# A change to a kernel

A Trainium2 kernel in raw Bass. Each change is traced through the code before it is run; then its result is given, and at the end why.

## The inputs

From the reference program:

~~~python
D_MODEL = 1024
BATCH = 1
SEQ = 128
DEPTH = 2
DEC_BATCH = 1
DEC_SEQ = 512
PAST_LEN = 128
GRID_W = 64
HEAD_DIM = 64
ATT_HEADS = 8
ATT_KV = 2
ATT_GROUP = ATT_HEADS // ATT_KV
WIN_HEADS = 8
WIN_KV = 2
WIN_GROUP = WIN_HEADS // WIN_KV
WINDOW = 128
Q_BLOCK = 128
ML_HEADS = 4
ML_DK = 64
ML_DV = 128
ML_CHUNK = 128
BRANCH_W = 512
N_BRANCH = 3
ROPE_THETA = 10000.0
AXIS_DIM = HEAD_DIM // 2
LN_EPS = 1e-6
RMS_EPS = 1e-6
F32 = jnp.float32
SPLIT_SIZES = (
    ATT_HEADS * HEAD_DIM, ATT_KV * HEAD_DIM, ATT_KV * HEAD_DIM, BRANCH_W,
    ML_HEADS * ML_DK, ML_HEADS * ML_DK, ML_HEADS * ML_DV, ML_HEADS * ML_DV,
    4 * ML_HEADS, BRANCH_W,
    WIN_HEADS * HEAD_DIM, WIN_KV * HEAD_DIM, WIN_KV * HEAD_DIM, BRANCH_W,
    N_BRANCH * D_MODEL,
)
N_IN = sum(SPLIT_SIZES)
kernel_name = 'hybrid_diffusion_prefix_trunk'
_drawn_inputs = setup_inputs
def setup_inputs(seed: int = 0) -> dict:
    key = jax.random.key(seed)
    ks = jax.random.split(key, 21)
    D = D_MODEL
    beta = (8.0 * DEPTH) ** -0.25
    def nrm(k, shape, scale=1.0):
        return jax.random.normal(k, shape, F32) * scale
    gate_bias_base = jnp.array([0.0, 3.0, 0.0, 3.0], F32)[None, :, None]
    return {
        'x_prompt': nrm(ks[0], (BATCH, SEQ, D)),
        'x_sample': nrm(ks[1], (DEC_BATCH, DEC_SEQ, D)),
        'cache_attn_k': nrm(ks[2], (DEC_BATCH, DEPTH, ATT_KV, PAST_LEN, HEAD_DIM)),
        'cache_attn_v': nrm(ks[3], (DEC_BATCH, DEPTH, ATT_KV, PAST_LEN, HEAD_DIM)),
        'cache_win_k': nrm(ks[4], (DEC_BATCH, DEPTH, WIN_KV, PAST_LEN, HEAD_DIM)),
        'cache_win_v': nrm(ks[5], (DEC_BATCH, DEPTH, WIN_KV, PAST_LEN, HEAD_DIM)),
        'state_mlstm_C': nrm(ks[6], (DEC_BATCH, DEPTH, 2, ML_HEADS, ML_DV, ML_DK), 0.1),
        'state_mlstm_n': nrm(ks[7], (DEC_BATCH, DEPTH, 2, ML_HEADS, ML_DK), 0.3),
        'state_mlstm_m': nrm(ks[8], (DEC_BATCH, DEPTH, 2, ML_HEADS)),
        'c': nrm(ks[9], (DEC_BATCH, D)),
        'c_ctx': nrm(ks[10], (D,)),
        'w_mod': nrm(ks[11], (DEPTH, D, 3 * D), 0.5 * D ** -0.5),
        'b_mod': nrm(ks[12], (DEPTH, 3 * D), 0.02),
        'w_in': nrm(ks[13], (DEPTH, D, N_IN), D ** -0.5),
        'qk_gain': 1.0 + nrm(ks[14], (DEPTH, 2, HEAD_DIM), 0.02),
        'sink_logit': nrm(ks[15], (DEPTH, WIN_KV, WIN_GROUP), 0.5),
        'mlstm_gate_bias': gate_bias_base + nrm(ks[16], (DEPTH, 4, ML_HEADS), 0.1),
        'w_branch': nrm(ks[17], (DEPTH, N_BRANCH, BRANCH_W, D), BRANCH_W ** -0.5),
        'w_out': nrm(ks[18], (DEPTH, D, D), beta * D ** -0.5),
        'ln_gain': 1.0 + nrm(ks[19], (DEPTH, D), 0.02),
        'ln_bias': nrm(ks[20], (DEPTH, D), 0.02),
    }
def setup_inputs(seed=0):
    import zlib
    import numpy as np
    out = dict(_drawn_inputs(seed))
    spreads = {}
    factors = {'cache_attn_k': 8.0,
     'cache_attn_v': 8.0,
     'cache_win_k': 8.0,
     'cache_win_v': 8.0,
     'state_mlstm_C': 8.0,
     'state_mlstm_n': 7.556,
     'state_mlstm_m': 7.739,
     'qk_gain': 2.736,
     'sink_logit': 64.0}
    for name, (base, spread) in spreads.items():
        noise = np.random.default_rng([zlib.crc32(name.encode()), seed]).standard_normal(out[name].shape)
        drawn = base * np.exp(spread * noise) if base else spread * noise
        out[name] = jnp.asarray(drawn.astype(out[name].dtype))
    for name, factor in factors.items():
        out[name] = (out[name] * factor).astype(out[name].dtype)
    return out
~~~

## The kernel

This version passes the check below. Parts that the changes do not touch are left out, as marked.

~~~python
from contextlib import ExitStack
import concourse.bass as bass
from concourse import mybir
F32 = mybir.dt.float32
F32R = mybir.dt.float32r
BF16 = mybir.dt.bfloat16
ALU = mybir.AluOpType
ACT = mybir.ActivationFunctionType
AX = mybir.AxisListType
P = 128
DEPTH = 2
D = 1024
KD = D // P
LT = 4
T = LT + 1
TOK = T * P
# ... lines 17 to 31 left out
BRANCH = {"A": 0, "B": 1, "C": 2}
MERGE_ORDER = ("A", "C", "B")
CHUNKS = [(0, 0), (1, 3), (0, 1), (1, 2), (0, 2), (1, 1), (0, 3), (1, 0), (0, LT), (1, LT)]
ROW0 = (0, 32)
GR = 36
# ... lines 37 to 51 left out
PV_AFTER = {"A": PT_AFTER + 4, "C": PT_AFTER + 5}
# ... lines 53 to 63 left out
class Pieces:
    def __init__(self):
# ... lines 66 to 68 left out
        self.last = {}
# ... lines 70 to 75 left out
        self.before = {}
        self.holder = {}
        self.turn = 0
    def add(self, layer, key, matrix, blocks, *columns, slots=None, of=None, by_act=False, last=T - 1):
        self.first[layer, key] = len(self.items)
        self.chunk[key] = blocks // 2
        for i, k in enumerate(range(0, blocks, 2)):
            p = len(self.items)
            same = [q for q in range(p) if (self.items[q][0] == "mod") == (matrix == "mod")]
            self.inner.append(sum(q not in self.last for q in same) if matrix != "mod" else len(same))
# ... lines 86 to 99 left out
        if matrix != "mod":
            self.last[len(self.items) - 1] = (layer, (*key, last))
class PsumPlan:
    def __init__(self):
        self.count = [0] * 8
        self.last = [None] * 8
# ... lines 106 to 108 left out
    def take(self, key, *banks):
        key = (self.layer, key)
        before = sorted({self.last[b] for b in banks if self.last[b]})
        lead = banks[0]
        self.count[lead] += 1
        for b in banks:
            self.last[b] = (lead, self.count[lead])
        self.use[key] = (lead, self.count[lead], before)
    def roll(self, key):
        self.take(key, self.rolling % 8)
        self.rolling += 1
    def roll_pair(self, key):
        self.rolling += self.rolling % 8 == 7
        self.take(key, self.rolling % 8, self.rolling % 8 + 1)
# ... lines 123 to 127 left out
KV_SLOTS = ("T1", "T2", "A1", "A2")
Q_SLOTS = ("M1", "M2", "w0", "w1")
Z_SLOTS = ("T1", "T2", "w0", "w1")
Z_STEPS = [(c, i) for two in ((0, 1), (2, 3)) for part in ((0, 1), (2, 3)) for c in two for i in part]
Z_BANKS = (0, 2, 0, 6)
def z_turns(l, br):
    if (l, br) == (1, "A"):
        return {3: ("qT", 0, 4), 5: ("qT", 1, 6), 8: ("kT", 0, 4), 9: ("kT", 1, 5), 10: ("kT", 2, 2),
                11: ("kT", 3, 3), 12: ("kT", 4, 2), 13: ("kT", 5, 3), 14: ("qT", 2, 4), 15: ("qT", 3, 4)}
    return {2: ("kT", 0, 4), 3: ("kT", 1, 5), 4: ("kT", 2, 6), 5: ("kT", 3, 7), 6: ("kT", 4, 4),
            7: ("kT", 5, 5), 8: ("qT", 0, 4), 10: ("qT", 1, 2), 13: ("qT", 2, 2), 15: ("qT", 3, 4)}
OUT_FIRST = (0, 1, 2)
def out_calls(l):
    if l == 0:
        return [(hf, OUT_FIRST) for hf in range(2)] + [(hf, (3, 4)) for hf in range(2)]
    return [(hf, OUT_FIRST) for hf in range(2)] + [(hf, (t,)) for t in (3, 4) for hf in range(2)]
def plan_program():
    pieces, psum = Pieces(), PsumPlan()
    for l in range(DEPTH):
        psum.layer = l
        plan_layer(l, pieces, psum)
    return pieces, psum
def late_modulation(l, psum, s):
    n = s - MOD_FROM
    if n >= 0 and n % 4 == 0 and n // 4 < len(LATE_CHUNKS[l]):
        psum.take(("gmod", n // 4), 6 + n // 4 % 2)
    n = s - MOD_FROM - 5
    if n >= 0 and n % 4 == 0 and n // 4 < len(LATE_CHUNKS[l]) and LATE_CHUNKS[l][n // 4][1] < 4:
        psum.take(("gmodT", n // 4), 6 + n // 4 % 2)
def plan_layer(l, pieces, psum):
    def add(*a, **k):
        pieces.add(l, *a, **k)
    kv_columns = [(base + NH * HD, 2 * KV * HD) for base in (COL_A, COL_C)]
    if l == 0:
        add(("kv",), "in", KD, *kv_columns)
        add(("A", "q"), "in", KD, (COL_A, HALF))
        for half in range(2):
            if half == 0:
                psum.take(("mod", 0), 5)
                for k in range(4):
                    psum.take(("xT", k), k)
                psum.take(("xTc", 0), 4)
                psum.take(("mod", 1), 6)
            else:
                psum.take(("mod", 2), 5)
                psum.take(("mod", 3), 6)
            for n in (2 * half, 2 * half + 1):
                psum.take(("modT", n), 5 + n % 2)
            if half == 1:
                for k in range(4, 8):
                    if k == 4:
                        psum.take(("xTc", 1), 7)
                    psum.take(("xT", k), 5 + k % 2)
            if half == 0:
                for t in range(T):
                    psum.take(("kv", t), t)
        for t in range(T):
            psum.roll(("A", "q", t))
    else:
        add(("kv",), "in", KD, *kv_columns, slots=KV_SLOTS, by_act=True)
        add(("A", "q"), "in", KD, (COL_A, HALF), slots=Q_SLOTS, by_act=True)
        for t in range(T):
            if t == 0:
                psum.take(("xT", 0), 4, 5)
            psum.take(("kv", t), 6 - 4 * (t % 2))
            if t + 1 < T:
                psum.take(("xT", t + 1), *((0, 1) if t % 2 == 0 else (4, 5)))
            psum.take(("A", "q", t), 7 - 4 * (t % 2))
        psum.rolling = 1
    for br in MERGE_ORDER:
        if br != "B":
            base = COL_A if br == "A" else COL_C
            for name, col in (("q", 0), ("z", NH * HD + 2 * KV * HD)):
                if (br, name) == ("A", "q"):
                    continue
                z = name == "z"
                add((br, name), "in", KD, (base + col, HALF), slots=Z_SLOTS if z else None,
                    by_act=z and br == "A", last=3 if z else T - 1)
                if not z:
                    for t in range(T):
# ... lines 208 to 218 stand in the diff
                    add(("gmod", ll, c), "mod", KD, (c * HALF, HALF), of=ll)
            for s in range(STEPS[br]):
                if s < NL:
                    psum.take((br, "S", s), *((2 * (s % 2), 2 * (s % 2) + 1) if br == "A" else (s % 3,)))
                if s == 1:
                    psum.take((br, "qT", LT), *((6, 7) if br == "A" else (4, 5)))
                if s == NL:
                    psum.take((br, "Sctx"), *((0, 1) if br == "A" else (6, 7)))
                p = s - PT_AFTER
                if 0 <= p < NL:
                    psum.take((br, "PT", p), (4 if br == "A" else 3) + p % 2)
                    if br == "A" and p % 4 == 0:
                        psum.take((br, "P5", p // 4), 6)
                if br == "C":
                    late_modulation(l, psum, s)
                v = s - PV_AFTER[br]
                if 0 <= v < NL and v % (2 * LT) == 0:
                    psum.take((br, "O", v // (2 * LT)), 7 if br == "A" else 5)
        else:
            for name, col in (("qk", 0), ("gates", None), ("v", 512), ("T", None), ("o", 1024)):
                if name == "gates":
                    psum.roll(("B", "gates", 0))
                    psum.roll(("B", "gates", 1))
                elif name == "T":
                    for t in range(T):
                        psum.roll(("B", "qkT", t))
                    psum.roll(("B", "C0T"))
                else:
# ... lines 247 to 254 stand in the diff
                if n < T:
                    psum.take(("B", "z", n), n)
                for item in slot:
                    psum.take(("B", *item), 5 + items % 3)
                    items += 1
# ... lines 260 to 268 stand in the diff
            add((br, "G", hf), "in", KD, (COL_G + i * D + hf * HALF, HALF))
            add((br, "BR", hf), ("branch", i), BW // P, (hf * HALF, HALF))
            for name in ("G", "BR"):
                for t in range(T):
                    psum.roll((br, name, hf, t))
                if br != "B" and (name, hf) == ("G", 0):
                    keys = [(br, "PTctx", 0), (br, "PTctx", 1), (br, "Octx")]
                    for key in keys:
                        psum.roll(key)
                    if br == "C":
                        for i in range(4):
                            psum.take(("gate", i), psum.use[l, keys[i % 3]][0])
                if (br, name, hf) == ("B", "G", 0):
                    for c in range(T):
                        psum.take(("B", "yT", c), 1 + c % 3)
    for t in range(T):
        if t < 3:
            psum.roll_pair(("mT", t))
    for hf in range(2):
        add(("out", hf), "out", KD, (hf * HALF, HALF), slots=OUT_SLOTS[hf])
    for n, (hf, tiles) in enumerate(out_calls(l)):
        for t in tiles:
            if (l, hf, t) == (DEPTH - 1, 1, LT):
                psum.roll(("out", 1, LT, 0))
                psum.roll(("out", 1, LT, 1))
            else:
                psum.roll(("out", hf, t))
        if n == 0:
            for t in (3, 4):
                psum.roll_pair(("mT", t))
def trunk_kernel(nc, x_prompt, x_sample, cache_attn_k, cache_attn_v, cache_win_k, cache_win_v,
                 state_C, state_n, state_m, c, c_ctx, w_mod, b_mod, w_in, qk_gain, sink_logit,
                 gate_bias, w_branch, w_out, ln_gain, ln_bias, consts,
                 y_prompt, y_sample, new_attn_k, new_attn_v, new_win_k, new_win_v,
                 new_C, new_n, new_m):
    pieces, psum = plan_program()
    NP = len(pieces.items)
    ctx = ExitStack()
    with ctx:
        ctx.enter_context(nc.allow_non_contiguous_dma(reason="states and columns of a few elements"))
        place = [0]
        base = nc.sbuf_base + (-nc.sbuf_base) % 64
        def at(name, shape, dt, offset):
            return nc.alloc_sbuf_tensor_at(name, shape, dt, offset=base + offset)
        def fixed(name, shape, dt, size=4):
            n = size
            for s in shape[1:]:
                n *= s
            n += -n % 32
            where = place[0]
            place[0] += n
            return at(name, shape, dt, where)
        def sem(name):
            return ctx.enter_context(nc.semaphore(name))
        act_T = fixed("act_T", [P, 2, KD, TOK], F32R)
        y_at = place[0]
        place[0] += 2 * 4 * TOK * 4
        wsp = fixed("wsp", [P, 2, 2, 2, HALF], F32R)
        merged_at = place[0]
        merged = fixed("merged", [P, T, D], F32)
        raw = fixed("raw", [P, 3, 2, HALF], F32)
        gate_at = place[0]
        gate_bc = fixed("gate_bc", [P, 2, D], F32)
        kv2 = at("kv2", [P, T, 2, KV * HD], F32, gate_at)
        ident = fixed("ident", [P, P], F32)
        rope = fixed("rope", [P, 2, LT, HD], F32)
        masks = fixed("masks", [P, 5, P], BF16, 2)
        ones = fixed("ones", [P, P], F32)
        cached = fixed("cached", [P, 2, 2, KV * HD], F32)
        C0 = fixed("C0", [P, 2, MH, HD], F32)
        n0 = fixed("n0", [P, 2, 2], F32)
        gains = fixed("gains", [P, 2, HD], F32)
        sink = fixed("sink", [P, 2, NH], F32)
        modc = fixed("modc", [P, 2 * KD, 2], F32)
        csil = fixed("csil", [P, KD, 32], F32)
        mrow = fixed("mrow", [P, 2, P], F32)
        bmod = fixed("bmod", [P, P], F32)
        gwraw = fixed("gwraw", [P, KD, 4 * MH], F32)
        gbias = fixed("gbias", [P, 1], F32)
        mcol = fixed("mcol", [P, 8], F32)
# ... lines 349 to 376 left out
        wcb = fixed("wcb", [P, 4, T], F32)
# ... lines 378 to 422 left out
        cols = at("cols", [P, T, 3, GR], F32, arena + 47200)
# ... lines 424 to 487 left out
        m_hi = each("m_hi")
# ... lines 489 to 501 left out
        def wait_done(eng, key, layer=None):
            lead, n, _ = use(key, layer)
            eng.wait_ge(bank_done[lead], n)
# ... lines 505 to 508 left out
        def done(key):
            return bank_done[bank_of(key)], 1
        def bank(key, second=0):
            return pb[:, bank_of(key) + second, :]
        def pair(key, inner):
            b = bank_of(key)
            return pb[:, b:b + 2, :].rearrange("p b (n i) -> p (b n) i", i=inner)
# ... lines 516 to 518 left out
        def wait_piece(eng, p):
            eng.wait_ge(raw_in[p % 3], pieces.loaded[p])
            former = pieces.before[p]
            if former in pieces.last:
                layer, key = pieces.last[former]
# ... lines 524 to 532 left out
            elif matrix == "out" and name == "M":
                wait_full(eng, ("mT", T - 1), l)
# ... lines 535 to 538 left out
            elif name == "T" and p >= pieces.first[l, ("C", "z")]:
# ... lines 540 to 548 left out
        def tile_cols(t):
            return slice(t * P, (t + 1) * P)
        @block.sync
        def _(sp):
# ... lines 553 to 561 left out
            for l in range(DEPTH):
# ... lines 563 to 636 left out
                for p in range(pieces.first[l, ("kv",)] + (3 if l == 0 else 0),
# ... lines 638 to 640 left out
                    if p == pieces.first[l, ("C", "G", 0)]:
# ... lines 642 to 677 left out
        def _(pool):
# ... lines 679 to 687 left out
            def split(p):
# ... lines 689 to 698 left out
                for j in range(2):
                    ins = pool.tensor_tensor(lo[:, j, :], raw[:, p % 3, j, 0:width], hi[:, j, :].bitcast(F32), ALU.subtract)
                ins.then_inc(raw_used, 1)
            def split_late(p, l):
                g = pieces.first[l, ("C", "G", 0)]
# ... lines 704 to 774 left out
        def _(pe):
# ... lines 776 to 779 left out
            for l in range(DEPTH):
# ... lines 781 to 839 left out
                def act_lhs(a, k, t):
                    return act_T[:, a, k, tile_cols(t)]
# ... lines 842 to 924 left out
                def attention(br):
                    bi = 0 if br == "A" else 1
                    kv_of = kvt if br == "A" else kv2
                    if br == "C":
# ... lines 929 to 938 left out
                    def gate_path():
                        first, turns = pieces.first[l, (br, "z")], z_turns(l, br)
                        for n, (c, i) in enumerate(Z_STEPS):
# ... lines 942 to 948 left out
                            for j in range(2):
                                k = 2 * i + j
                                for m, (a, wa) in enumerate(((0, 0), (0, 1), (1, 0))):
                                    for h in range(2):
                                        mm = pe.matmul(pb[:, b + h, 0:320], w[:, wa, j, tile_cols(c)],
                                                       act_T[:, a, k, h * 320:(h + 1) * 320],
# ... lines 955 to 1072 left out
                    for s in range(STEPS[br]):
# ... lines 1074 to 1081 left out
                        if br == "C":
# ... lines 1083 to 1085 left out
                    def context(i, t):
# ... lines 1087 to 1090 left out
                        if br == "C" and (i, t) == (2, T - 1):
# ... lines 1092 to 1095 left out
                def mlstm():
# ... lines 1097 to 1099 left out
                    for i, cs in enumerate((slice(0, TOK // 2), slice(TOK // 2, TOK))):
                        acquire(("B", "gates", i))
                        for k in range(KD):
                            for n, (a, part) in enumerate(((0, 0), (0, 1), (1, 0))):
                                mm = pe.matmul(pb[:, bank_of(("B", "gates", i)), 0:cs.stop - cs.start],
                                               gw[:, part, k, :], act_T[:, a, k, cs],
# ... lines 1106 to 1110 left out
                        transpose_blocks(("B", "qkT", t), lambda i: tokqk[:, t, i // 2, tile_cols(i % 2)], 4)
# ... lines 1112 to 1114 left out
                    def columns():
                        pe.wait_ge(rows_act[l], 4)
                        acquire(("B", "cols"))
                        acquire(("B", "wcb"))
                        for t in range(T):
                            b = bank_of(("B", "cols") if t < LT else ("B", "wcb"))
# ... lines 1121 to 1123 left out
                            if t == LT - 1:
                                mm.then_inc(*full(("B", "cols")))
                        for d in range(2):
                            last = r1[0:GR, (P - 1 if d == 0 else 0)::P]
                            for h in range(MH):
                                r = ROW0[d] + h
                                n = 128 + (2 * d + h // 2) * T
                                mm = pe.matmul(pb[half(h % 2), bank_of(("B", "wcb")), n:n + T],
                                               ident[0:GR, r:r + 1].to_broadcast([GR, HD]), last,
                                               start=True, stop=True)
                        mm.then_inc(*full(("B", "wcb")))
# ... lines 1135 to 1191 left out
                    def scores(c):
                        t = ORDER[c]
                        key = ("B", "ST", c)
# ... lines 1195 to 1203 left out
                    def outputs(c, d):
                        t = ORDER[c]
                        key = ("B", "ND", c, d)
# ... lines 1207 to 1222 left out
                        else:
                            wait_done(pe, ("B", "ST", c))
# ... lines 1225 to 1240 left out
                            transpose_blocks(("B", "yT", c), lambda n: hs[:, ORDER[c], tile_cols(n)], 4)
                def merged_turned(t):
                    pe.wait_ge(merged_ready[l], t + 1)
                    transpose_blocks(("mT", t), lambda i: merged[:, t, tile_cols(i)], KD)
# ... lines 1245 to 1247 left out
                for bi, br in enumerate(MERGE_ORDER):
# ... lines 1249 to 1274 left out
                for n, (hf, tiles) in enumerate(calls):
                    project(("out", hf), tiles=tiles, tile_ready=(lambda t: wait_done(pe, ("mT", t))) if hf == 0 else None,
# ... lines 1277 to 1297 left out
        def _(act):
# ... lines 1299 to 1313 left out
            for l in range(DEPTH):
# ... lines 1315 to 1337 left out
                def q_rounded(br, t):
                    bi = 0 if br == "A" else 1
                    if br == "C" and t == LT:
# ... lines 1341 to 1344 left out
                if l == 0:
                    for k in range(0, KD, 2):
# ... lines 1347 to 1356 left out
                        act.copy(act_T[:, 0, k, :], ufull[:, 0, :]).then_inc(u_hi[0], 1)
# ... lines 1358 to 1362 left out
                        act.copy(act_T[:, 0, k + 1, :], ufull[:, 1, :]).then_inc(u_hi[0], 1)
                    for t in range(T):
                        of_kv(t)
                def attention(br):
# ... lines 1367 to 1380 left out
                    def turned(what, t):
# ... lines 1382 to 1386 left out
                        else:
                            act.copy(qT[:, :, tile_cols(t)], pair((br, "qT", t), P)).then_inc(*done((br, "qT", t)))
# ... lines 1389 to 1441 left out
                    def exponent_context(part):
                        b = bank_of((br, "Sctx"))
                        if part == 0:
                            act.wait_ge(nm_ready[l], (bi + 1) * (NL + 1))
                            if br == "C":
# ... lines 1447 to 1452 left out
                    def exponent(s):
# ... lines 1454 to 1461 left out
                        if br == "C":
# ... lines 1463 to 1500 left out
                    for s in range(STEPS[br]):
                        if s == 1:
                            turned("qT", LT)
                        if br == "C" and s < NL:
# ... lines 1505 to 1520 left out
                    if br == "C":
# ... lines 1522 to 1526 left out
                def mlstm():
# ... lines 1528 to 1544 left out
                        act.copy(kTm[:, :, tile_cols(t)], src[:, 1]).then_inc(*done(("B", "qkT", t)))
# ... lines 1546 to 1556 left out
                    def decay(m):
                        key = ("B", "GB", m)
                        wait_full(act, key)
                        if m == 0:
                            wait_done(act, ("B", "wcb"))
                        d = m if m < 2 else (m - 2) // MH
                        for i in range(LT):
# ... lines 1564 to 1566 left out
                            ins = act.activation(dst, pb[:, bank_of(key), tile_cols(i)], ACT.Exp,
                                                 bias=cols[:, t, 0, r:r + 1], scale=-1.0)
# ... lines 1569 to 1579 left out
                    for c in range(T):
                        t = ORDER[c]
                        for d in range(2):
                            key = ("B", "ND", c, d)
# ... lines 1584 to 1593 left out
                        act.copy(yT[:, 0, :, tile_cols(ORDER[c])], bank(("B", "yT", c)).rearrange("p (j q) -> p j q", j=4))\
                            .then_inc(y_hi[l], 1)
                for bi, br in enumerate(MERGE_ORDER):
# ... lines 1597 to 1609 left out
                for t in range(T):
                    wait_full(act, ("mT", t))
                    act.mul(act_T[:, 0, :, tile_cols(t)], pair(("mT", t), P), 0.5).then_inc(m_hi[l], 1)
                if l == 0:
# ... lines 1614 to 1623 left out
                    def modulated(t):
# ... lines 1625 to 1628 left out
                        src = pair(("xT", t), P)
# ... lines 1630 to 1634 left out
                        act.copy(act_T[:, 0, :, tile_cols(t)], utmp[t % 2][:, :, :]).then_inc(*done(("xT", t)))
# ... lines 1636 to 1672 left out
        def _(dve):
# ... lines 1674 to 1682 left out
            for l in range(DEPTH):
# ... lines 1684 to 1705 left out
                if l == 0:
# ... lines 1707 to 1716 left out
                    for t in range(T):
                        dve.tensor_scalar(xh[:, t, :], xh[:, t, :], mv2[:, t, 0:1], rstd2[:, t:t + 1],
                                          ALU.subtract, ALU.mult).then_inc(xn_ready[0], 1)
# ... lines 1720 to 1730 left out
                    def u_lo(k):
                        dve.wait_ge(u_hi[0], k + 1)
                        dve.tensor_tensor(act_T[:, 1, k, :], ufull[:, k % 2, :], act_T[:, 0, k, :].bitcast(F32), ALU.subtract)\
# ... lines 1734 to 1783 left out
                def k_lo(br):
                    bi, kv_of = branch(br)
                    dve.wait_ge(k_done[here[0]], bi + 1)
                    for t in range(T + 1):
                        dve.wait_ge(k_hi[here[0]], bi * (T + 1) + t + 1)
                        src = (kv_of[:, t, 0, :] if t < T else cached[:, bi, 0, :]).rearrange("p (v d) -> p v d", v=KV)
                        for e in range(2):
                            ins = dve.tensor_tensor(ks[:, t, :, 1, e, :], src, ks[:, t, :, 0, e, :],
                                                    ALU.subtract)
# ... lines 1793 to 1830 left out
                def q_lo(br, t):
                    bi, _ = branch(br)
                    dve.wait_ge(q_hi[here[0]], bi * T + t + 1)
                    dve.tensor_tensor(tokq[:, t, :, 1, :], tokq[:, t, :, 1, :], tokq[:, t, :, 0, :],
                                      ALU.subtract).then_inc(q_ready[here[0]], 1)
# ... lines 1836 to 1847 left out
                def attention(br):
                    bi, kv_of = branch(br)
                    if br == "C":
# ... lines 1851 to 1902 left out
                    def normalise_context():
                        wait_done(dve, (br, "Sctx"))
                        total = lsumc[:, :]
                        if br == "C":
# ... lines 1907 to 1933 left out
                    def normalise(s):
# ... lines 1935 to 1937 left out
                        if br == "C":
# ... lines 1939 to 1943 left out
                        total = den if br == "C" else lsum
# ... lines 1945 to 1955 left out
                    def y_lo_context():
                        dve.wait_ge(y_hi[l], bi * T + T)
                        dve.tensor_tensor(yT[:, 1, :, HALF:TOK], ytmp[:, :].rearrange("p (j q) -> p j q", j=4),
                                          yT[:, 0, :, HALF:TOK].bitcast(F32), ALU.subtract).then_inc(y_ready[l], 1)
# ... lines 1960 to 1966 left out
                    def y_lo(j):
                        dve.wait_ge(y_hi[l], bi * T + j + 1)
                        cs = slice(0, HALF)
                        dve.tensor_tensor(yT[:, 1, j, cs], ytmp[:, :], yT[:, 0, j, cs].bitcast(F32), ALU.subtract)\
# ... lines 1971 to 1983 left out
                    for s in range(STEPS[br]):
# ... lines 1985 to 1989 left out
                        if br == "C":
# ... lines 1991 to 2001 left out
                def mlstm():
                    wait_full(dve, ("C", "BR", 1, T - 1))
# ... lines 2004 to 2009 left out
                    for d in range(2):
                        for g in range(2):
                            o = 64 * g + ROW0[d]
                            ins = dve.tensor_tensor(gw[:, 1, :, o:o + MH],
                                                    gwraw[:, :, (2 * d + g) * MH:(2 * d + g + 1) * MH],
                                                    gw[:, 0, :, o:o + MH].bitcast(F32), ALU.subtract)
# ... lines 2016 to 2033 left out
                    step(dve.scalar_tensor_tensor(out=rf[0:GR, :], in0=rf[0:GR, :], scalar=0.0, in1=r1[0:GR, :],
                                                  op0=ALU.min, op1=ALU.subtract))
# ... lines 2036 to 2043 left out
                    step(dve.tensor_tensor(rw[0:GR, :], rw[0:GR, :], rb[0:GR, :], ALU.subtract))
                    for n, (d, t) in enumerate(CHUNKS):
                        r = slice(ROW0[d], ROW0[d] + MH)
                        last = t * P + (P - 1 if d == 0 else 0)
# ... lines 2048 to 2050 left out
                        if t == LT or 0 <= to < LT:
                            step(dve.tensor_tensor(mcol[r, to:to + 1], rb[r, last:last + 1], rg[r, last:last + 1],
                                                   ALU.add))
                    tiles = lambda row: row[0:GR, :].rearrange("p (t q) -> p t q", t=T)
                    dve.tensor_tensor(tiles(r1), tiles(rg), mcol[0:GR, 0:T].unsqueeze(2).to_broadcast([GR, T, P]),
                                      ALU.subtract)
                    dve.tensor_tensor(rb[0:GR, :], rb[0:GR, :], rg[0:GR, :], ALU.add)
                    for d in range(2):
                        r = slice(ROW0[d], ROW0[d] + MH)
                        g3 = rg[r, :].rearrange("p (t q) -> p t q", t=T)[:, :, (P - 1 if d == 0 else 0)]
                        ins = dve.tensor_tensor(rf[r, :].rearrange("p (t q) -> p t q", t=T),
                                                rw[r, :].rearrange("p (t q) -> p t q", t=T),
                                                g3.unsqueeze(2).to_broadcast([MH, T, P]), ALU.subtract)
                    ins.then_inc(rows_dve[l], 1)
                    for i, (split, row, n) in enumerate(((RX, rg, TOK), (R1X, r1, HALF))):
                        dve.wait_ge(rx_hi[l], i + 1)
                        dve.tensor_tensor(split[GR_LO:GR2, :], row[0:GR, 0:n], split[0:GR, :].bitcast(F32),
                                          ALU.subtract).then_inc(rx_ready[l], 1)
# ... lines 2069 to 2071 left out
                    dve.tensor_copy(CT[:, :, 0, :, 0:DV], bank(("B", "C0T")).rearrange("p (a j v) -> p a j v", a=2, j=2))\
                        .then_inc(*done(("B", "C0T")))
                    wait_full(dve, ("B", "cols"))
                    dve.tensor_copy(cols[:, 0:LT, :, :].rearrange("p t a r -> p (t a r)"),
                                    bank(("B", "cols"))[:, 0:LT * 3 * GR]).then_inc(*done(("B", "cols")))
                    wait_full(dve, ("B", "wcb"))
                    b = bank_of(("B", "wcb"))
                    dve.tensor_copy(cols[:, LT, :, :].rearrange("p a r -> p (a r)"), pb[:, b, 0:3 * GR])
                    dve.tensor_copy(wcb[:, :, :].rearrange("p a t -> p (a t)"), pb[:, b, 128:128 + 4 * T])\
                        .then_inc(*done(("B", "wcb")))
                    wait_done(dve, ("B", "cols"))
                    wait_done(dve, ("B", "wcb"))
                    for n in range(8):
                        d, i = n % 2, n // 2
                        t = LT if n >= 2 * (LT - 1) else (i if d == 0 else LT - 1 - i)
                        dve.tensor_tensor(kw[:, n, :].rearrange("p (h d) -> p h d", h=MH),
                                          tokqk[:, t, 1, :].rearrange("p (h d) -> p h d", h=MH),
                                          cols[:, t, 2, ROW0[d]:ROW0[d] + MH].unsqueeze(2).to_broadcast([P, MH, HD]),
                                          ALU.mult).then_inc(kw_ready[l], 1)
                    dve.wait_ge(kw_ready[l], 8)
                    dve.tensor_copy(pick[:, :, :].rearrange("p m (b q) -> p (m b) q", b=2),
                                    own[:, :].bitcast(F32).unsqueeze(2).to_broadcast([P, 2 * MH, HD])).then_inc(pick_ready[l], 1)
                    def query_decay(m):
                        key = ("B", "W", m)
                        d, j = m // 2, m % 2
                        if m == 0:
                            for t in range(LT):
                                wait_done(dve, ("B", "qkT", t))
                        wait_full(dve, key)
                        dve.tensor_tensor(qw[:, d, j, :], bank(key), qTm[:, j, 0:HALF], ALU.mult).then_inc(*done(key))
                    def state_update(n):
                        key = ("B", "CS", n)
                        d, i = n % 2, n // 2
                        t = i if d == 0 else LT - 1 - i
                        wait_full(dve, key)
                        if i:
                            wait_done(dve, ("B", "CS", n - 2))
                        else:
                            wait_done(dve, ("B", "C0T"))
                        for j in range(2):
                            ins = dve.scalar_tensor_tensor(out=CT[:, d, i + 1, j, :], in0=CT[:, d, i, j, :],
                                                           scalar=wcb[:, 2 * d + j, t:t + 1],
                                                           in1=pb[:, bank_of(key), j * 256:j * 256 + DV + 1],
                                                           op0=ALU.mult, op1=ALU.add)
                        ins.then_inc(*done(key))
                    def final_state(d):
                        key = ("B", "CX", d)
                        wait_full(dve, key)
                        dve.tensor_copy(co[:, d, 0:256], bank(key)[:, 0:256])
                        dve.tensor_copy(co[0:1, d, 256:512], pb[0:1, bank_of(key), 256:512]).then_inc(*done(key))
                    def gate_z(t):
                        dve.wait_ge(z_tanh[l], 8 + t + 1)
                        z = ztmp[:, t % 2, :]
                        dve.scalar_tensor_tensor(out=z, in0=z, scalar=1.0, in1=bank(("B", "z", t)),
                                                 op0=ALU.add, op1=ALU.mult).then_inc(*done(("B", "z", t)))
                    def gate_zo(t):
                        wait_done(dve, ("B", "o", t))
                        wait_done(dve, ("B", "z", t))
                        dve.scalar_tensor_tensor(out=zo[:, t, :], in0=zo[:, t, :], scalar=1.0, in1=ztmp[:, t % 2, :],
                                                 op0=ALU.add, op1=ALU.mult).then_inc(zo_ready[l], 1)
                    for n, slot in enumerate(SLOTS):
                        t = n - 3 * T
                        for what, m in slot:
                            if what != "GB":
                                {"W": query_decay, "CS": state_update, "CX": final_state}[what](m)
                        if t >= 0:
                            gate_z(t)
                            if t < T - 1:
                                gate_zo(t)
                    def decayed(c, d):
                        t = ORDER[c]
                        n = 2 * c + d
                        wait_full(dve, ("B", "ST", c))
                        wait_done(dve, ("B", "GB", d if t == LT else 1 + 2 * MH))
                        if n >= 3:
                            wait_full(dve, ("B", "ND", (n - 3) // 2, (n - 3) % 2))
                        e = (emc[:, d, :, :] if t == LT else em[:, d, :, t, :]).rearrange("p (j b) q -> p b j q", b=2)
                        b = bank_of(("B", "ST", c))
                        ins = dve.tensor_tensor(sT[:, (n + 1) % 3, :, :, :], pb[:, b:b + 2, 0:2 * P]
                                                .rearrange("p b (j q) -> p b j q", j=2), e, ALU.mult)
                        ins.then_inc(*(done(("B", "ST", c)) if d else (st_ready[l], 1)))
                    def denominator(c, d):
                        t = ORDER[c]
                        key = ("B", "ND", c, d)
                        b = bank_of(key)
                        wait_full(dve, key)
                        total = pb[:, b:b + 2, DV::256]
                        step(dve.scalar_tensor_tensor(out=dn[:, d, :, :], in0=total, scalar=-1.0,
                                                      in1=cols[:, t, 1, ROW0[d]:ROW0[d] + MH]
                                                      .rearrange("p (j b) -> p b j", b=2), op0=ALU.mult, op1=ALU.max))
                        step(dve.tensor_tensor(dn[:, d, :, :], dn[:, d, :, :], total, ALU.max))
                        dve.reciprocal(rdn[:, d, :, :], dn[:, d, :, :]).then_inc(rdn_ready[l], 1)
                    def finish(c):
                        t = ORDER[c]
                        for d in range(2):
                            wait_done(dve, ("B", "ND", c, d))
                        dve.tensor_tensor(hs[:, t, :], hs[:, t, :], t4[:, c % 2, :], ALU.add).then_inc(t4_used[l], 1)
                        dve.wait_ge(t4_used[l], c + 1)
                        dve.wait_ge(zo_ready[l], T if t == LT else t + 1)
                        dve.scalar_tensor_tensor(out=hs[:, t, :], in0=hs[:, t, :], scalar=0.25, in1=zo[:, t, :],
                                                 op0=ALU.mult, op1=ALU.mult).then_inc(hy_ready[l], 1)
                    for d in range(2):
                        decayed(0, d)
                    for c in range(T):
                        for d in range(2):
                            if c + 1 < T:
                                decayed(c + 1, d)
                            denominator(c, d)
                        if c:
                            finish(c - 1)
                        else:
                            gate_zo(T - 1)
                    finish(T - 1)
                    dve.wait_ge(stored[l], 16 * (4 + 6))
                    for c in range(T):
                        cs = tile_cols(ORDER[c])
# ... lines 2188 to 2193 stand in the diff
                    else:
                        attention(br)
                    for hf in range(2):
# ... lines 2197 to 2207 stand in the diff
                                if br == MERGE_ORDER[-1] and hf == 1:
# ... lines 2209 to 2219 stand in the diff
                gated_at = {}
                ends = {}
                def gated(hf, t):
                    key = ("out", hf, t)
                    gated_at[hf, t] = len(gated_at) % 2
                    wait_full(dve, key)
                    dve.tensor_tensor(ot[:, gated_at[hf, t], :], bank(key), gate_bc[:, 1 if t == LT else 0, hf * HALF:(hf + 1) * HALF],
                                      ALU.mult).then_inc(*done(key))
                def added(hf, t):
                    cs = slice(hf * HALF, (hf + 1) * HALF)
                    wait_done(dve, ("out", hf, t))
                    step(dve.scalar_tensor_tensor(out=xh[:, t, cs], in0=xh[:, t, cs], scalar=ALPHA,
                                                  in1=ot[:, gated_at[hf, t], :], op0=ALU.mult, op1=ALU.add))
                    ends[hf, t] = marked(dve.bn_stats(out=stats[:, t, hf, :], in_=xh[:, t, cs]))
                def mean(t):
                    dve.wait_ge(dve_step[l], ends[1, t])
                    step(dve.bn_aggr(out=mv[:, t, :], in_=stats[:, t, :, :].rearrange("p a b -> p (a b)")))
                    dve.tensor_scalar(ve[:, t:t + 1], mv[:, t, 1:2], EPS, None, ALU.add).then_inc(ln_var[l], 1)
                    dve.scalar_tensor_tensor(out=xh[:, t, :], in0=xh[:, t, :], scalar=mv[:, t, 0:1],
                                             in1=lnrow[:, 0, :], op0=ALU.subtract, op1=ALU.mult)\
                        .then_inc(centred[l], 1)
                def scaled(t):
                    dve.wait_ge(ln_rstd[l], t + 1)
                    dve.wait_ge(centred[l], t + 1)
                    dve.scalar_tensor_tensor(out=xh[:, t, :], in0=xh[:, t, :], scalar=rstd[:, t:t + 1],
                                             in1=lnrow[:, 1, :], op0=ALU.mult, op1=ALU.add).then_inc(x1_ready[l], 1)
                def next_mean(t):
                    dve.wait_ge(x1_ready[l], t + 1)
                    for i in range(2):
                        ins = dve.bn_stats(out=stats2[:, t, i, :], in_=xh[:, t, i * HALF:(i + 1) * HALF])
                    step(ins)
                    step(dve.bn_aggr(out=mv2[:, t, :], in_=stats2[:, t, :, :].rearrange("p a b -> p (a b)")))
                    dve.tensor_scalar(ve2[:, t:t + 1], mv2[:, t, 1:2], EPS, None, ALU.add).then_inc(xn_var[1], 1)
                def next_shift(t):
                    dve.wait_ge(xn_rstd[1], t + 1)
                    dve.scalar_tensor_tensor(out=nmr[:, t:t + 1], in0=mv2[:, t, 0:1], scalar=-1.0,
                                             in1=rstd2[:, t:t + 1], op0=ALU.mult, op1=ALU.mult).then_inc(next_ready[1], 1)
                def modulated(t):
                    w = 1 if t == LT else 0
                    wait_full(dve, ("xT", t), 1)
                    if t >= 2:
                        dve.wait_ge(u_ready[1], t - 1)
                    src = pb[:, use(("xT", t), 1)[0]:use(("xT", t), 1)[0] + 2, :].rearrange("p b (n i) -> p (b n) i", i=P)
                    for k in range(KD // 2):
                        ins = dve.tensor_scalar(utmp[t % 2][:, k, :], src[:, k, :], modc[:, KD + k, w:w + 1],
                                                modc[:, k, w:w + 1], ALU.mult, ALU.add)
                    ins.then_inc(u_half[1], 1)
                def remainder(t):
                    wait_done(dve, ("xT", t), 1)
                    dve.tensor_tensor(act_T[:, 1, :, tile_cols(t)], utmp[t % 2][:, :, :],
                                      act_T[:, 0, :, tile_cols(t)].bitcast(F32), ALU.subtract).then_inc(u_ready[1], 1)
                gated(0, 0)
                gated(0, 1)
                added(0, 0)
                gated(0, 2)
                added(0, 1)
                added(0, 2)
                gated(1, 0)
                added(1, 0)
                mean(0)
                gated(1, 1)
                gated(1, 2)
                scaled(0)
                if l == 0:
                    next_mean(0)
                added(1, 1)
                if l == 0:
                    next_shift(0)
                mean(1)
                added(1, 2)
                scaled(1)
                if l == 0:
                    next_mean(1)
                    modulated(0)
                    mean(2)
                    remainder(0)
                    next_shift(1)
                    scaled(2)
                    next_mean(2)
                    gated(0, 3)
# ... lines 2300 to 2337 left out
                else:
# ... lines 2339 to 2366 left out
                    dve.scalar_tensor_tensor(out=xh[:, LT, :], in0=xh[:, LT, :], scalar=mv[:, LT, 0:1],
                                             in1=lnrow[:, 0, :], op0=ALU.subtract, op1=ALU.mult)\
# ... lines 2369 to 2417 left out
~~~

## The check

Each version is built for the chip and then run in the instruction-level simulator with its race detector on. The run must end, and the outputs must be finite and agree with the reference within bounds. A version can fail by a data race, a semaphore race, a deadlock, NaN or inf, wrong values, a read of memory that it has not written, or a refusal by the build. The simulator fills memory that was never written with NaN and refuses most reads of bytes that still belong to an earlier tile.

## Change 1, to the kernel above

~~~diff
--- before.py
+++ after.py
@@ -208,11 +208,14 @@
                         psum.roll((br, name, t))
                     continue
                 turns = z_turns(l, br)
+                other = 2 if (l, br) == (0, "C") else 0
                 for n, (c, i) in enumerate(Z_STEPS):
                     if i == 0:
-                        psum.take((br, "z", c), Z_BANKS[c], Z_BANKS[c] + 1)
+                        b = Z_BANKS[c] ^ other if Z_BANKS[c] < 4 else Z_BANKS[c]
+                        psum.take((br, "z", c), b, b + 1)
                     if n in turns:
                         what, t, b = turns[n]
+                        b = b ^ other if b < 4 else b
                         psum.take((br, what, t), *((b,) if what == "kT" else (b, b + 1)))
             if br == "C":
                 for ll, c in LATE_CHUNKS[l]:
@@ -247,8 +250,8 @@
                     add(("B", name), "in", KD, (COL_B + col, HALF))
                     for t in range(T):
                         psum.roll(("B", name, t))
-            psum.take(("B", "cols"), 5)
-            psum.take(("B", "wcb"), 6)
+            psum.take(("B", "cols"), 7)
+            psum.take(("B", "wcb"), 4 if l == 0 else 5)
             add(("B", "z"), "in", KD, (COL_B + COL_B_GATES + 4 * MH - COL_B, HALF))
             items = 0
             for n, slot in enumerate(SLOTS):
@@ -260,9 +263,10 @@
             psum.take(("B", "ST", 0), 6, 7)
             for c in range(T):
                 if c + 1 < T:
-                    psum.take(("B", "ST", c + 1), *((4, 5) if c % 2 == 0 else (6, 7)))
+                    psum.take(("B", "ST", c + 1), *((0, 1) if c == 0 else (4, 5) if c % 2 == 0 else (6, 7)))
                 for d in range(2):
-                    psum.take(("B", "ND", c, d), 2 * d, 2 * d + 1)
+                    b = 4 if (c, d) == (0, 0) else 2 * d
+                    psum.take(("B", "ND", c, d), b, b + 1)
             psum.rolling = 4
         for hf in range(2):
             i = BRANCH[br]
@@ -2188,6 +2192,11 @@
                         dve.wait_ge(y_hi[l], 2 * T + c + 1)
                         dve.tensor_tensor(yT[:, 1, :, cs], bank(("B", "yT", c)).rearrange("p (j q) -> p j q", j=4),
                                           yT[:, 0, :, cs].bitcast(F32), ALU.subtract).then_inc(*done(("B", "yT", c)))
+                def merged_lo(t):
+                    dve.wait_ge(m_hi[l], t + 1)
+                    dve.scalar_tensor_tensor(out=act_T[:, 1, :, tile_cols(t)], in0=pair(("mT", t), P), scalar=0.5,
+                                             in1=act_T[:, 0, :, tile_cols(t)].bitcast(F32), op0=ALU.mult,
+                                             op1=ALU.subtract).then_inc(*done(("mT", t)))
                 for bi, br in enumerate(MERGE_ORDER):
                     if br == "B":
                         mlstm()
@@ -2197,11 +2206,17 @@
                         cs = slice(hf * HALF, (hf + 1) * HALF)
                         for t in range(T):
                             key = (br, "BR", hf, t)
+                            last = (br, hf, t) == (MERGE_ORDER[-1], 1, T - 1)
+                            if last:
+                                merged_lo(0)
                             wait_full(dve, key)
                             wait_done(dve, (br, "G", hf, t))
                             dst = merged[:, t, cs] if bi == 0 else mt[:, t % 2, :]
                             dve.scalar_tensor_tensor(out=dst, in0=tg[:, t, :], scalar=1.0, in1=bank(key),
                                                      op0=ALU.add, op1=ALU.mult).then_inc(*done(key))
+                            if last:
+                                merged_lo(1)
+                                merged_lo(2)
                             if bi:
                                 wait_done(dve, key)
                                 ins = dve.tensor_tensor(merged[:, t, cs], merged[:, t, cs], mt[:, t % 2, :], ALU.add)
@@ -2209,11 +2224,8 @@
                                     ins.then_inc(merged_ready[l], 1)
                                 else:
                                     step(ins)
-                for t in range(T):
-                    dve.wait_ge(m_hi[l], t + 1)
-                    dve.scalar_tensor_tensor(out=act_T[:, 1, :, tile_cols(t)], in0=pair(("mT", t), P), scalar=0.5,
-                                             in1=act_T[:, 0, :, tile_cols(t)].bitcast(F32), op0=ALU.mult,
-                                             op1=ALU.subtract).then_inc(*done(("mT", t)))
+                for t in (3, 4):
+                    merged_lo(t)
                 dve.wait_ge(late_in[l], 16 * (T + 2))
                 for i in range(4):
                     wait_done(dve, ("gate", i))
~~~

### Trace

1. The diff, hunk by hunk.
   - Hunk 1: for `(l, br) == (0, "C")`, z and turn banks below 4 are XORed with 2.
   - Hunk 2: `cols` moves from bank 5 to 7. `wcb` moves from 6 to 4 (l = 0) or 5 (l = 1).
   - Hunk 3: `ST 1` moves from banks 4,5 to 0,1. `ND (0,0)` moves from 0,1 to 4,5. Only bank_done and the full semaphores move with them.
   - Hunks 4 to 6: the final `merged_lo` loop on DVE becomes a function. Tile 0 runs before the last BR is consumed, tiles 1 and 2 after its first operation, and tiles 3 and 4 at the old place. It touches act_T[:, 1], `m_hi` and the mT banks.

2. Hunk 1, l = 0, C. `Z_STEPS` has i == 0 at n = 0, 2, 8, 10. The z pairs were (0,1), (2,3), (0,1), (6,7) and become (2,3), (0,1), (2,3), (6,7). qT 1 at n = 10 and qT 2 at n = 13 move from (2,3) to (0,1). Could qT 1 now land on an open z? At n = 10 the last holder of 0,1 is z 1, just as z 1 was the last holder of 2,3 before. `take` records it in `before`. The turns with banks 4 to 7 do not change, and the halves stay aligned pairs. Afterwards S 0 and S 1 (banks 0 and 1) wait for qT 2, and S 2 waits for z 2. Both earlier consumers are issued before S. No cycle shows in the printed lines.

3. Hunk 2, rolling counter. For l = 0, A's q leaves 5. A adds 23 (four sets of 5, and 3 context keys) to give 28, C's q gives 33, and C's 23 give 56, which is bank 0. In B, qk takes 0-4, gates 5,6, v 7,0,1,2,3, qkT 4,5,6,7,0, C0T 1 and o 2-6. So `cols` in 7 follows qkT 3, and `wcb` in 4 follows o 2. For l = 1 the counter is set to 1, and B starts at 52, which is bank 4. There qkT takes 0-4, C0T 5 and o 6,7,0,1,2. So `cols` follows o 1, and `wcb` in 5 follows C0T.

4. Can `columns()` wait for something DVE does only later? It acquires both keys first. For l = 1 that needs C0T done, and DVE's `tensor_copy(CT[...], bank(("B", "C0T")))` stands before `wait_full(dve, ("B", "cols"))`. The l = 0 predecessors, qkT 3 and o 2, are earlier than the old ones, o 3 and o 4. Item banks cycle over 5, 6, 7. z 4 in bank 4 waits for `wcb` at l = 0, which DVE releases before the slot loop. No cycle and no shared bank appears.

5. Hunk 3, table of takes:
   - ST 0: 6,7
   - ST 1: 0,1
   - ND 00: 4,5
   - ND 01: 2,3
   - ST 2: 6,7
   - ND 10: 0,1
   - ND 11: 2,3
   - ST 3: 4,5
   - ND 20: 0,1
   - ND 21: 2,3
   - ST 4: 6,7

   ST 1 waits for z 0 and z 1. ND 00 waits for z 4 and the last item in bank 5. DVE passes all of its slot work before `decayed(0, d)`. ND 10 waits for ST 1 done, which comes from `decayed(1, 1)`. That waits only for ST 1 full, GB done and ND 00 full. There is no deadlock, and every PSUM reuse is covered by `before`.

6. Did the old bank order guard anything other than PSUM? Formerly ND 00 and ND 10 shared pair 0,1, so PE's ND 10 waited for ND 00 to be done. DVE's `denominator(c, d)` writes `rdn[:, d, :, :]`, indexed by d only, then increments `rdn_ready`. The ND loop on ACT, whose body is left out, is the evident consumer. `finish` waits for ND done before it uses `hs` and `t4`, and no printed DVE line reads rdn or releases an ND bank. So `denominator(1, 0)` overwrites the reciprocals that ACT reads for ND 00.

7. Which wait now stands between that ACT read and the DVE write? After `denominator(0, 0)` DVE runs:
   - `decayed(1, 1)`, which waits for ND 00 full;
   - `denominator(0, 1)`, which waits for ND 01 full;
   - `gate_zo(T - 1)`, which waits for o 4 and z 4 done, both ahead of the ND phase;
   - `decayed(2, 0)`, which waits for ST 2 full, a GB done and ND 01 full (n = 4);
   - `denominator(1, 0)`, which waits for ND 10 full, then its own steps.

   ND full is a PE increment. GB is released by ACT before its `for c in range(T)` loop. The first `finish`, with its ND done waits, comes after both denominators of c = 1. None of these is ACT's completion of ND 00.

8. Could PE supply it transitively? ND 10 acquires the ST 1 release, which is DVE's. ST 2, planned just before it, acquires the ST 0 release, also DVE's. ND 01 had followed z 2 and z 3. ND 11 does wait for ND 01 done by ACT, but comes after ND 10. ST 3 waits for ND 00 done, later still. Part of `outputs` and `scores` is left out, but the printed part, `wait_done(pe, ("B", "ST", c))`, names DVE's release. The old plan needed no further wait, since the bank pair carried it. So the write after read on `rdn[:, 0]` is unordered. The Trainium architecture page says the engines run in parallel and synchronise only through semaphores, so being earlier in time gives no order.

9. Are the other reuses of rdn covered? d = 1 keeps pair 2,3 throughout, so ND 11 waits for ND 01. ND 20 waits for ND 10 on pair 0,1, and so on up to c = 4. Only the pass from (0,0) to (1,0) lost its guard, once per layer. `dn` is used by DVE alone.

10. Hunks 4 to 6: does `merged_lo(0)` before the last BR deadlock? Rolling starts at 4 in B. hf 1 has G on 6,7,0,1,2 and BR on 3,4,5,6,7. mT 0 then takes 0,1, after G 1,2 and G 1,3, which are already consumed. BR 1,4 is in bank 7, which mT 0 to 2 do not use if `roll_pair` advances by two (that line is left out). mT 1 takes 2,3 (G 1,4 and BR 1,0), and mT 2 takes 4,5 (BR 1,1 and BR 1,2). DVE has released these before it waits. `merged_turned(0)` needs `merged_ready` 1, raised at t = 0. Tiles 1 and 2 need 2 and 3, both raised before t = 4.

11. Does act_T[:, 1] still have readers when `merged_lo(0)` writes? The write follows `m_hi`, which follows mT 0 full on PE, after the G matmuls. The Trainium skill's TensorE page has matmuls completing in program order. `merged_lo(1)` and `(2)` touch neither `mt` nor `merged`. The later add for t = 4 keeps `wait_done(dve, key)`. Tiles 3 and 4 come after all the merges. The operands are the former ones: one PSUM input, one SBUF input, SBUF output. This part closes.

12. Weighing. The bank moves and the early remainders show no cycle. The fault is the lost order between ACT's read of `rdn[:, 0]` for ND (0,0) and DVE's write in `denominator(1, 0)`, caused by placing ND (0,0) on 4,5 while ND (1,0) stays on 0,1. It holds on every schedule as a missing edge, first in layer 0. Values would probably still be right, since ACT is likely to be ahead, so the race detector is what would meet it. The remaining doubt is a wait in the left-out lines of `outputs`. The forecast is a data race.

Verdict before the run: it fails with a data race (chance of passing: 14 in 100).

### Result

The version failed with a data race.

~~~text
RaceCondition: Single-core race (core 0)
WRITE(rdn_98) without proper synchronization with prior op READ(rdn_98) which is Activation instruction #403, but this WRITE is only synchronized with Activation instructions through #402.
Prior Instruction I-11963 : ACT Activation wait:S[rdn_ready0]>=1 out=[dt.float32@hs_157_set+2048:[[2560, 128], [1, 128]]] in=[dt.float32@pb_set+2048:[[4096, 128], [1, 128]], 0, dt.float32@rdn_98_set:[[8, 128], [1, 1]], 0] func=ActivationFunctionType.Identity 
Current Instruction I-14280 : DVE Reciprocal wait:S[dve_step0]>=217 out=[dt.float32@rdn_98_set:[[8, 128], [1, 4]]] in=[dt.float32@dn_96_set:[[8, 128], [1, 4]]]  update:S[rdn_ready0]++1
~~~

## Trying a fix

Steps 6 to 8 found this fault: `Reciprocal` I-14280 on DVE rewrites `rdn_98` while ACT's I-11963, which waited for `rdn_ready0` >= 1, is its unordered reader for ND (0,0). The repair has to supply ACT's release of ND (c-1,d) before `dve.reciprocal`; naming it there keeps the new banks.

~~~diff
--- before.py
+++ after.py
@@ -2165,4 +2165,6 @@
                                                       .rearrange("p (j b) -> p b j", b=2), op0=ALU.mult, op1=ALU.max))
                         step(dve.tensor_tensor(dn[:, d, :, :], dn[:, d, :, :], total, ALU.max))
+                        if c:
+                            wait_done(dve, ("B", "ND", c - 1, d))
                         dve.reciprocal(rdn[:, d, :, :], dn[:, d, :, :]).then_inc(rdn_ready[l], 1)
                     def finish(c):
~~~

Each reciprocal for c > 0 now follows ACT's release of the previous user of the same `d`. The old bank plan already implied this order, so no cycle should arise; later waits restate what the pairs give. Later increments on leads 4, 0 and 2 follow these waits. The remaining risk is another guard lost with the bank moves, or a fault in the early `merged_lo` calls, which come after the reported race. Chance of passing: 83 in 100.

The patched version passed the check.

The run confirms that the added order ends the race and that the kept bank moves and early `merged_lo` calls pass; the patched version was not run on a chip. The patch cures the fault. Only the wait for (1,0) adds an order; the others restate the bank pairs. It gives up DVE's overlap of that reciprocal with ACT's work on ND (0,0). A PE wait before ND (1,0) would serve too.

## Why change 1 failed

Two engines that share an SBUF buffer need a semaphore path from the last reader to the next writer. The Trainium skill's architecture page gives the ground: engines run in parallel and only semaphores order them. Before the change the shared bank pair supplied that path, through DVE's `wait_full(dve, key)`. A chip is exposed too: a late ACT would scale ND (0,0) by the wrong reciprocals. How often that happens is not run.

The trace in hindsight. The forecast was right, and by the right cause. Steps 6 to 8 decided it.

Step 10 has a false statement: "DVE has released these before it waits". G (1,4) is among the banks meant, and `wait_done(dve, (br, "G", hf, t))` shows that DVE waits for its release. The order still holds, because that wait precedes `merged_lo(1)`.

Points of the cause rested on left-out lines, among them that ACT reads `rdn`, that GB is released before ACT's ND loop, and that no further wait in `outputs` and `scores` covers the read. The message settles the first and shows that no unseen wait covered the read. The patched version keeps the bank moves and the early `merged_lo` calls, so the simulator found no deadlock in them.

To carry over. When a PSUM key moves to another bank, list the SBUF buffers whose reuse was ordered only by the old bank's release, here `rdn[:, d]` between ND (0,0) and ND (1,0), and check that each still has a semaphore path from its last reader to its next writer.
